# A change to a kernel

A Trainium2 kernel in raw Bass. Each change is traced through the code before it is run; then its result is given, and at the end why.

## The inputs

From the reference program:

~~~python
D_MODEL = 1024
BATCH = 1
SEQ = 256
DEPTH = 2
N_MIXERS = 2
N_GLA_LAYERS = (DEPTH + 1) // 2
N_ATTN_LAYERS = DEPTH // 2
GRID_W = 64
GLA_HEADS = 4
GLA_KEY_DIM = D_MODEL // 2
GLA_VAL_DIM = D_MODEL
GLA_DK = GLA_KEY_DIM // GLA_HEADS
GLA_DV = GLA_VAL_DIM // GLA_HEADS
GLA_GATE_RANK = 16
GLA_GATE_NORMALIZER = 16.0
GLA_CHUNK = 64
GLA_IN_DIM = 2 * GLA_KEY_DIM + 2 * GLA_VAL_DIM + 2 * GLA_GATE_RANK
ATTN_HEAD_DIM = 128
ATTN_Q_HEADS = D_MODEL // ATTN_HEAD_DIM
ATTN_KV_HEADS = 2
ATTN_GROUP = ATTN_Q_HEADS // ATTN_KV_HEADS
ATTN_QKV_DIM = (ATTN_Q_HEADS + 2 * ATTN_KV_HEADS) * ATTN_HEAD_DIM
QUERY_BLOCK = 128
ROPE_THETA = 10000.0
ROPE_PAIRS_PER_AXIS = ATTN_HEAD_DIM // 4
D_FF = 2816
CONV_WIDTH = 3
NORM_EPS = 1e-6
N_A = (DEPTH + 1) // 2
N_B = DEPTH // 2
WIDTH = 3 * D_MODEL // 2
LRU_HEADS = 12
LRU_BLOCK = WIDTH // LRU_HEADS
CONV_A = 4
CONV_B = 3
LRU_C = 8.0
_drawn_inputs = setup_inputs
def setup_inputs(seed=0):
    out = dict(first_inputs(seed))
    for name, value in second_inputs(seed + 1).items():
        if name != "x":
            out[name + "_2"] = value
    return out
def setup_inputs(seed=0):
    import zlib
    import numpy as np
    out = dict(_drawn_inputs(seed))
    spreads = {}
    factors = {'norm_mix': 3.498,
     'norm_ffn': 4.679,
     'gla_norm': 7.648,
     'attn_q_norm': 8.0,
     'attn_k_norm': 8.0,
     'ffn_b_conv': 4.774,
     'norm_g_2': 3.184,
     'a_conv_b_2': 9.587,
     'a_gate_b_2': 33.029,
     'final_g_2': 8.026}
    for name, (base, spread) in spreads.items():
        noise = np.random.default_rng([zlib.crc32(name.encode()), seed]).standard_normal(out[name].shape)
        drawn = base * np.exp(spread * noise) if base else spread * noise
        out[name] = __import__('jax').numpy.asarray(drawn.astype(out[name].dtype))
    for name, factor in factors.items():
        out[name] = (out[name] * factor).astype(out[name].dtype)
    return out
~~~

## The kernel

This version passes the check below. Parts that the changes do not touch are left out, as marked.

~~~python
import math
from contextlib import ExitStack
import numpy as np
import concourse.bass as bass
from concourse import mybir
P = 128
D = 1024
S = 256
T = S // P
KC = D // P
EPS = 1e-6
GLA_HEADS, GLA_DK, GLA_DV, GLA_RANK, CHUNK = 4, 128, 256, 16, 64
GLA_KEYS = GLA_HEADS * GLA_DK
GATE_NORM = 16.0
Q_HEADS, KV_HEADS, HD = 8, 2, 128
# ... lines 16 to 18 left out
LRU_HEADS = WIDTH // P
LRU_C = 8.0
UNIT = 2048
RAW = 3
RING = 6
FFN_ITERS = D_FF // 256
LRU_ITERS = LRU_HEADS // 2
# ... lines 26 to 28 left out
FFN_UNITS = 3 * FFN_ITERS
# ... lines 30 to 32 left out
U_LRU = U_FFN[1] + FFN_UNITS
U_SC = U_LRU + 3 * LRU_ITERS
# ... lines 35 to 38 left out
NORMS = ["mix0", "turn", "ffn0", "mix1", "ffn1", "lru", "sc"]
# ... lines 40 to 42 left out
C_LCONV = C_GB + 2 * GLA_HEADS
C_LGB = C_LCONV + 5 * LRU_HEADS
C_LAM = C_LGB + 2 * LRU_HEADS
C_SCONV = C_LAM + LRU_HEADS
N_PAR = C_SCONV + 3 * SC_ITERS
# ... lines 48 to 50 left out
    g, f, first, full = 0, 0, {}, {}
# ... lines 52 to 56 left out
        first[name], full[name] = g, f + 1
        g, f = g + banks, f + signals
    return first, full
# ... lines 60 to 70 stand in the diff
    return base + k if e == 0 else base + 3 * e - 1 + k
def ffn_unit(base, e, k):
    return up_unit(base, e, k) - (e == FFN_ITERS - 1)
MOVED = {base + FFN_UNITS - 5 + n: base + FFN_UNITS - 5 + m for base in U_FFN for n, m in ((0, 1), (1, 2), (2, 0))}
LRU_UNIT = lru_plan()
BRANCH_BANK, GATE_BANK, HEAD_BANKS = 0, 2, (1, 3)
SCORE_BANKS = [GEN["kv"] % 4, (GEN["kv"] + 1) % 4]
# ... lines 78 to 85 stand in the diff
NTH = {n: i for i, n in enumerate(NORMS)}
HALVES = 2 * T
FRONT = {n: i + 2 * (i > 0) for i, n in enumerate(NORMS)}
HI = {n: (1 + KC) * i - (KC if i else 0) for i, n in enumerate(NORMS)}
LO = KC
WARM = 29
N_CONSTS = 2
COPIES = 3
# ... lines 94 to 100 stand in the diff
ROOTS = ["ffn0", "mix1", "ffn1", "lru", "sc", "final"]
SUMS = {"mix0": 0, "gla": 4, "ffn0": 6, "mix1": 10, "ffn1": 14, "lru": 18, "sc": 22, "final": 26}
class Chain:
    def __init__(self, eng, sem):
        self.eng, self.sem, self.n, self.per, self.i = eng, sem, 0, 0, 0
    def mark(self, ins):
        ins.then_inc(self.sem, 1)
        self.n += 1
    def wait(self):
        self.eng.wait_ge(self.sem, self.n + self.per * self.i)
# ... lines 111 to 115 left out
def two_block_kernel(nc, x_in, stream, par_in, row_in, wr_in, gup_in, gatew_in, rope_in, out):
# ... lines 117 to 119 left out
    with ctx:
        def sem(name):
            return ctx.enter_context(nc.semaphore(name))
# ... lines 123 to 129 left out
        raw = put("raw", [P, RAW, UNIT])
        w_hi = put("w_hi", [P, RING, UNIT], f32r)
        w_lo = put("w_lo", [P, RING, UNIT], f32r)
# ... lines 133 to 135 left out
        par = put("par", [P, N_PAR])
# ... lines 137 to 147 left out
        stat, mean, rstd = (put(n, [P, 20]) for n in ("stat", "mean", "rstd"))
        sp4, sp8, lam_e, lam_s, lam_q, lam_p = (put(n, [P, LRU_HEADS]) for n in ("sp4", "sp8", "lam_e", "lam_s", "lam_q", "lam_p"))
        xn_at = top
        xn = put("xn", [P, T, D])
        a_hi = put("a_hi", [P, 2, 2, S], f32r)
        a_lo = put("a_lo", [P, 2, 2, S], f32r)
# ... lines 154 to 185 left out
        xc, gg, rg, ig, ug, iu = stage(stage_at, gatew_at, *((n, [P, 2, S]) for n in ("xc", "gg", "rg", "ig", "ug", "iu")))
        xb, sgate, su, aa = stage(xn_at, xn_at + 4 * T * D, *((n, [P, 2, S]) for n in ("xb", "sgate", "su", "aa")))
        yy, actl = ig, iu
        pp, ct, sgs, ys, acts = stage(stage_at, gatew_at, *((n, [P, S]) for n in ("pp", "ct", "sgs", "ys", "acts")))
        ring = ctx.enter_context(nc.psum_tensor("ring", [P, 4, 512], f32))
        acc = ctx.enter_context(nc.psum_tensor("acc", [P, T, D], f32))
# ... lines 192 to 194 left out
        bank_done = sem("bank_done")
# ... lines 196 to 198 left out
        raw_loaded = [sem(f"raw_loaded{s}") for s in range(RAW)]
        hi_split = sem("hi_split")
        lo_split = sem("lo_split")
        used = sem("used")
        filled = sem("filled")
        ring_free = sem("ring_free")
        acc_free = [sem(f"acc_free{t}") for t in range(T)]
# ... lines 206 to 214 stand in the diff
        h_lo_ready = sem("h_lo_ready")
        heads_hi_ready = sem("heads_hi_ready")
        made = sem("made")
# ... lines 218 to 223 left out
        gate_ready = sem("gate_ready")
        act_ready = sem("act_ready")
        a_hi_ready, a_lo_ready = sem("a_hi_ready"), sem("a_lo_ready")
# ... lines 227 to 238 left out
        ri_ready, tanh_ready, decay_ready, sqrt_ready = (sem(n) for n in ("ri_ready", "tanh_ready", "decay_ready", "sqrt_ready"))
# ... lines 240 to 242 left out
        branch_free = sem("branch_free")
        conv_ready = sem("conv_ready")
        gate_free = sem("gate_free")
# ... lines 246 to 249 left out
        def turned_at(name, t, kc, n=1):
# ... lines 251 to 269 left out
        def _(sp):
# ... lines 271 to 293 left out
            for base in U_FFN:
                end = base + FFN_UNITS - 5
# ... lines 296 to 377 left out
        def _(act):
            own = Chain(act, act_own)
            def split(u, i=0, half=False):
                n = UNIT // 2 if half else UNIT
                act.wait_ge(raw_loaded[u % RAW], 16 * (u // RAW + 1) + 16 * (RING // RAW) * i)
                if u >= RING:
                    act.wait_ge(used, u - RING + 1 + RING * i)
                nc.scalar.activation(w_hi[:, u % RING, 0:n], raw[:, u % RAW, 0:n], ACT.Copy).then_inc(hi_split, 1)
# ... lines 386 to 388 left out
            def sums(t, name, halves=(0, 1)):
                for half in halves:
                    if name != "mix0":
                        act.wait_ge(*((half_added, T * LAYERS.index(name) + t + 1), (acc_free[t], FREED[name]))[half])
                    at = slice(half * 512, (half + 1) * 512)
                    squared_x = rtmp[:, at] if (name, t) == ("ffn1", 0) else xn[:, t, at]
                    nc.scalar.activation(squared_x, x[:, t, at], ACT.Square, scale=D ** -0.5,
                                         accum_out=stat[:, 2 * t + half:2 * t + half + 1]).then_inc(sumsq, 1)
            def rooted(name, t):
                n = T * ROOTS.index(name) + t
                act.wait_ge(half_ready, n + 1)
                act.wait_ge(sumsq, SUMS[name] + 2 * t + 2)
                nc.scalar.activation(root[:, n:n + 1], stat[:, 2 * t + 1:2 * t + 2], ACT.Sqrt, bias=half_mean[:, t:t + 1]).then_inc(root_ready, 1)
            def root_table(name):
                n = T * len(ROOTS) + ROOTS.index(name)
                nc.scalar.activation(root[:, n:n + 1], ident[:, 0:1], ACT.Sqrt)
            def high(name, t, kc):
                c = C_GAMMA[name] + kc
                return nc.scalar.activation(h_hi[:, kc, t * P:(t + 1) * P], turned_at(name, t, kc), ACT.Copy, scale=par[:, c:c + 1])
            def turned0(name):
                act.wait_ge(x_turned, HALVES * NTH[name] + 2)
                for kc in range(4, KC):
                    last = high(name, 0, kc)
                last.then_inc(h_hi_ready, 1)
            def turned1(name):
                for kc in range(KC):
                    if kc % 4 == 0:
                        act.wait_ge(x_turned, HALVES * NTH[name] + 3 + kc // 4)
                    high(name, 1, kc).then_inc(h_hi_ready, 1)
            def early_boundary(name, u):
                sums(0, name)
                rooted(name, 0)
                sums(1, name, (0,))
                turned0(name)
# ... lines 423 to 438 stand in the diff
                sums(t, "mix0")
            act.wait_ge(consts_loaded, 16 * N_CONSTS)
            nc.scalar.activation(copies(wr_hi), wr[:, :, :].unsqueeze(2).to_broadcast([P, KC, COPIES, 2 * GLA_RANK]),
                                 ACT.Copy).then_inc(wr_hi_ready, 1)
# ... lines 443 to 447 left out
            nc.scalar.activation(lam_e[:, :], lam_p[:, :], ACT.Exp, scale=-1.0).then_inc(lam_ready, 1)
            split(2)
            act.wait_ge(gup_loaded, 16 * COPIES)
            nc.scalar.activation(gup[:, :, :], gup_raw[:, :, :], ACT.Copy).then_inc(gup_hi_ready, 1)
# ... lines 452 to 557 left out
            def squares(t, half):
# ... lines 559 to 567 left out
                at = slice(half * 512, (half + 1) * 512)
                nc.scalar.activation(squared(t)[:, at], acc[:, t, at], ACT.Square).then_inc(sq_ready, 1)
            def exps2(n):
# ... lines 571 to 575 left out
                for k in range(2):
                    h = 2 * j + k
                    nc.scalar.activation(pm[:, n % 2, k, :], ring[:, SCORE_BANKS[n % 2], k * S:(k + 1) * S], ACT.Exp,
                                         bias=nb[:, n % 2, k:k + 1], scale=rstd[:, Q_HEADS * t + h:Q_HEADS * t + h + 1],
# ... lines 580 to 639 left out
            def branch_taken(j):
                act.wait_ge(used, LRU_UNIT["x", j] + 1)
                if j == 0:
                    nc.scalar.activation(xb[:, :, :], ring[:, 0:2, S:2 * S], ACT.Copy).then_inc(branch_crossed, 1)
                else:
                    act.wait_ge(conv_ready, j)
                    nc.scalar.activation(xb[:, :, :], ring[:, BRANCH_BANK, :].rearrange("p (k s) -> p k s", k=2),
                                         ACT.Copy).then_inc(branch_free, 1)
            def gates(e):
                for k in range(2):
                    act.wait_ge(filled, FULL["lru"] + 2 * e + k)
                    for r, buf in ((0, rg), (1, ig)):
                        c = C_LGB + 2 * (2 * e + k) + r
# ... lines 653 to 669 stand in the diff
                    act.wait_ge(sp4_ready, 1)
                for k in range(2):
                    h = 2 * e + k
                    nc.scalar.activation(ug[:, k, :], rg[:, k, :], ACT.Tanh, scale=sp4[:, h:h + 1]).then_inc(tanh_ready, 1)
            def lru_taps(j):
                if j:
                    act.wait_ge(branch_used, j)
                act.wait_ge(branch_free, j + 1)
                for k in range(2):
                    c = C_LCONV + 5 * (2 * j + k)
                    last = nc.scalar.activation(xc[:, k, :], xb[:, k, :], ACT.Identity,
                                                scale=par[:, c + 3:c + 4], bias=par[:, c + 4:c + 5])
                last.then_inc(taps_ready, 1)
            def decays(e):
# ... lines 684 to 693 stand in the diff
                    nc.scalar.activation(gg[:, :, :], ring[:, 2:4, S:2 * S], ACT.Copy).then_inc(gate_crossed, 1)
                    act.wait_ge(gate_summed, 1)
                    gate = gg[:, :, :]
                else:
                    act.wait_ge(gate_free, j)
                    gate = ring[:, GATE_BANK, :].rearrange("p (k s) -> p k s", k=2)
                nc.scalar.activation(sgate[:, :, :], gate, ACT.Sigmoid).then_inc(gate_ready, 1)
            def act_high(e):
                act.wait_ge(act_ready, STEP_LRU + e + 1)
                act.wait_ge(used, LRU_UNIT["d", e - 2] + 1 if e >= 2 else U_LRU)
                nc.scalar.activation(a_hi[:, e % 2, :, :], actl[:, :, :], ACT.Copy).then_inc(a_hi_ready, 1)
            for j in range(LRU_ITERS):
                e, plan = j - 1, LRU_AHEAD[j]
                branch_taken(j)
                if j:
# ... lines 709 to 746 stand in the diff
                crossed(up_unit(U_SC, e, 0) + 1 + 6 * i, 0)
                if splits and not first:
                    split(U_SC + 5 + 3 * e, i, half=sc_half(U_SC + 5 + 3 * e))
                act.wait_ge(pp_ready, e + 1 + 2 * i)
                nc.scalar.activation(ct[:, :], pp[:, :], ACT.Identity, scale=par[:, bass.ds(c + 2, 1)], bias=0.0).then_inc(taps_ready, 1)
# ... lines 752 to 757 left out
                else:
                    act.wait_ge(used, up_unit(U_SC, e, 1) + 1)
                    gate = ring[:, 2, S:2 * S]
                nc.scalar.activation(sgs[:, :], gate, ACT.Silu).then_inc(gate_ready, 1)
                act.wait_ge(act_ready, STEP_SC + e + 1 + 2 * i)
# ... lines 763 to 778 left out
        def _(dve):
            own = Chain(dve, dve_own)
            def split(u, i=0, half=False):
                n = UNIT // 2 if half else UNIT
# ... lines 783 to 803 stand in the diff
                        inverted(name, t)
                else:
                    dve.wait_ge(rms_ready, RMS[name] + t + 1)
                at = slice(half * 512, (half + 1) * 512)
                nc.vector.tensor_scalar(xn[:, t, at], x[:, t, at], rstd[:, t:t + 1], None, ALU.mult).then_inc(xn_ready, 1)
            def front(name, t=0, b=0):
                c = C_GAMMA[name] + 4 * b
                dve.wait_ge(x_turned, HALVES * NTH[name] + 2 * t + b + 1)
                nc.vector.tensor_tensor(h_hi[:, 4 * b:4 * b + 4, t * P:(t + 1) * P],
                                        turned_at(name, t, 4 * b, 4).rearrange("p (k s) -> p k s", k=4),
                                        par[:, c:c + 4].unsqueeze(2).to_broadcast([P, 4, P]), ALU.mult).then_inc(h_front, 1)
# ... lines 815 to 827 left out
            def low_of(name, t, b):
                if (t, b) == (0, 0):
                    dve.wait_ge(h_front, FRONT[name] + 1)
                else:
                    dve.wait_ge(h_hi_ready, HI[name] + 1 + (4 * b + 4 if t else 0))
                for kc in range(4 * b, 4 * b + 4):
                    c = C_GAMMA[name] + kc
                    part = slice(t * P, (t + 1) * P)
                    last = nc.vector.scalar_tensor_tensor(out=h_lo[:, kc, part], in0=turned_at(name, t, kc), scalar=par[:, c:c + 1],
                                                          in1=h_hi[:, kc, part].bitcast(f32), op0=ALU.mult, op1=ALU.subtract)
                    if kc % 2 == 1:
                        last.then_inc(h_lo_ready, 1)
            def residual(layer, units, t, halves=(0, 1)):
                for half in halves:
                    if (t, half) != (T - 1, 1):
                        dve.wait_ge(bank_done, (2 * T - 1) * (layer - 1) + 2 * t + half + 1)
                    else:
                        dve.wait_ge(used, units)
# ... lines 846 to 863 stand in the diff
                for half in range(2):
                    normed(name, 0, half)
                residual(layer, units, 1, (0,))
                front(name)
                low_of(name, 0, 0)
                residual(layer, units, 1, (1,))
                low_of(name, 0, 1)
                for half in range(2):
                    normed(name, 1, half)
# ... lines 873 to 879 stand in the diff
                                        ALU.add).then_inc(summed, 1)
            def two(bank):
# ... lines 882 to 893 left out
            nc.vector.tensor_tensor(copies(wr_lo), wr[:, :, :].unsqueeze(2).to_broadcast([P, KC, COPIES, 2 * GLA_RANK]),
                                    copies(wr_hi).bitcast(f32), ALU.subtract).then_inc(wr_lo_ready, 1)
# ... lines 896 to 956 left out
            for d in range(2):
# ... lines 958 to 962 left out
                for h in range(GLA_HEADS):
                    order = slice(None) if d == 0 else slice(S - 1, None, -1)
# ... lines 965 to 967 left out
            def differences(h):
                for d in range(2):
                    by_chunk = la[:, d, h, :].rearrange("p (c n) -> p c n", n=CHUNK)
                    end = by_chunk[:, :, CHUNK - 1:CHUNK] if d == 0 else by_chunk[:, :, 0:1]
# ... lines 972 to 1014 left out
            for t in range(T):
                dve.wait_ge(rms_ready, RMS["gla"] + t + 1)
                for h in range(GLA_HEADS):
                    at = slice(h * GLA_DV, (h + 1) * GLA_DV)
# ... lines 1019 to 1134 left out
            for t in range(T):
                scale = rstd[:, 16 + t * KV_HEADS:16 + (t + 1) * KV_HEADS].unsqueeze(2).to_broadcast([P, KV_HEADS, HD])
# ... lines 1137 to 1260 left out
            def scanned(e, k):
                own.mark(nc.vector.tensor_tensor_scan(out=yy[:, k, :], data0=aa[:, k, :], data1=iu[:, k, :], initial=0.0,
                                                      op0=ALU.mult, op1=ALU.add))
            def decayed(e):
                dve.wait_ge(branch_used, e + 1)
                dve.wait_ge(decay_ready, 2 * e + 2)
                own.mark(nc.vector.scalar_tensor_tensor(out=iu[:, :, :], in0=aa[:, :, :], scalar=1.0, in1=iu[:, :, :],
                                                        op0=ALU.add, op1=ALU.mult))
                own.wait()
            def recurrence(e):
                decayed(e)
                dve.wait_ge(sqrt_ready, e + 1)
                own.mark(nc.vector.tensor_tensor(iu[:, :, :], su[:, :, :], iu[:, :, :], ALU.mult))
                own.wait()
# ... lines 1275 to 1280 stand in the diff
                if j == 0:
                    dve.wait_ge(gate_crossed, 1)
                    nc.vector.tensor_tensor(gg[:, :, :], ring[:, 2:4, 0:S], gg[:, :, :], ALU.add).then_inc(gate_summed, 1)
                    dve.wait_ge(gate_summed, 1)
                    gate = gg[:, :, :]
                else:
                    dve.wait_ge(act_ready, STEP_LRU + j)
                    gate = two(GATE_BANK)
                dve.wait_ge(gate_ready, STEP_LRU + j + 1)
                nc.vector.tensor_tensor(gg[:, :, :], gate, sgate[:, :, :], ALU.mult).then_inc(gate_free, 1)
            def act_low(e):
                dve.wait_ge(a_hi_ready, STEP_LRU + e + 1)
                nc.vector.tensor_tensor(a_lo[:, e % 2, :, :], actl[:, :, :], a_hi[:, e % 2, :, :].bitcast(f32),
                                        ALU.subtract).then_inc(a_lo_ready, 1)
            for j in range(LRU_ITERS):
                e, plan = j - 1, LRU_AHEAD[j]
# ... lines 1297 to 1341 stand in the diff
                dve.wait_ge(summed, SUM_SC + 2 * e + 1 + 4 * i)
                nc.vector.tensor_tensor(pp[:, :], usum[:, 0, 0, :], usum[:, 0, 1, :], ALU.mult).then_inc(pp_ready, 1)
                if splits:
                    split(U_SC + 4 + 3 * e, i, half=sc_half(U_SC + 4 + 3 * e))
                dve.wait_ge(taps_ready, 2 * STEP_LRU + LRU_ITERS + e + 1 + 2 * i)
# ... lines 1347 to 1349 left out
                own.mark(nc.vector.scalar_tensor_tensor(out=ct[:, 2:S], in0=pp[:, 0:S - 2], scalar=par[:, bass.ds(c, 1)],
                                                        in1=ct[:, 2:S], op0=ALU.mult, op1=ALU.add))
                if splits:
                    summing(SUM_SC + 2 * e + 2 + 4 * i, 1)
# ... lines 1354 to 1364 stand in the diff
                    split(U_SC + 5 + 3 * e, i, half=sc_half(U_SC + 5 + 3 * e))
                dve.wait_ge(a_hi_ready, STEP_SC + e + 1 + 2 * i)
                nc.vector.tensor_tensor(a_lo[:, e % 2, 0, :], acts[:, :], a_hi[:, e % 2, 0, :].bitcast(f32),
                                        ALU.subtract).then_inc(a_lo_ready, 1)
# ... lines 1369 to 1382 left out
            for t in range(T):
                inverted("final", t)
                nc.vector.scalar_tensor_tensor(out=xn[:, t, :], in0=x[:, t, :], scalar=rstd[:, t:t + 1],
                                               in1=row[:, R_FINAL:R_FINAL + D], op0=ALU.mult, op1=ALU.mult).then_inc(out_ready, 1)
        @block.tensor
        def _(pe):
            PARTS = ((0, 0), (0, 1), (1, 0))
            h_parts, w_parts, a_parts = (h_hi, h_lo), (w_hi, w_lo), (a_hi, a_lo)
            def ready(u, i=0):
                pe.wait_ge(lo_split, u + 1 + RING * i)
# ... lines 1393 to 1410 stand in the diff
            def has_high(name, t, kc):
                if t == 1 and name == "mix0":
                    if kc % 4 == 0:
# ... lines 1414 to 1420 left out
            def has_low(name, kc):
                pe.wait_ge(h_lo_ready, LO * NTH[name] + kc + 1)
            def has_low_of(name, t, kc):
                if kc % 2 == 0:
                    pe.wait_ge(h_lo_ready, LO * NTH[name] + 4 * t + kc // 2 + 1)
            def merged(u, k, i=0, done=None):
# ... lines 1427 to 1429 left out
                for f in range(2):
                    for kc in range(KC):
                        lo = kc * 256 + f * P
                        nc.tensor.matmul(ring[:, 2 * k + f, :], w_hi[:, u % RING, lo:lo + P], hh[:, kc, :, :],
                                         start=kc == 0, stop=False, skip_group_check=True)
                    for kc in range(KC):
                        lo = kc * 256 + f * P
# ... lines 1437 to 1443 stand in the diff
                        both = ring[:, 2 * k + f, :].rearrange("p (c s) -> p c s", c=2)[:, :, t * P:(t + 1) * P]
                        last = nc.tensor.matmul(both, w_hi[:, (u + k) % RING, lo:lo + P], hh[:, kc, :, t * P:(t + 1) * P],
                                                start=first, stop=end, skip_group_check=True)
                    return last
                for b in range(2):
# ... lines 1449 to 1455 stand in the diff
                            high_weights(k, kc, 0, first=kc == 0)
                for k in range(2):
                    ready(u + k)
                    for kc in range(KC):
# ... lines 1460 to 1467 left out
                    last.then_inc(used, 1)
            def wide(u, b, i=0, g=None, free=None):
                ready(u, i)
                if free is not None:
                    pe.wait_ge(*free)
                if g is not None:
                    bank(g, i)
                slot = u % RING
                for f in range(2):
                    for kc in range(KC):
                        for n, (a, c) in enumerate(PARTS):
                            lo = kc * 256 + f * P
                            last = nc.tensor.matmul(ring[:, b, f * S:(f + 1) * S], w_parts[a][:, slot, lo:lo + P],
                                                    h_parts[c][:, kc, :], start=kc == 0 and n == 0,
                                                    stop=kc == KC - 1 and n == 2, skip_group_check=True)
                last.then_inc(used, 1)
            def tall(u, lhs, kcs, first, end, i=0, layer_ends=False, tiles=range(T), halves=(0, 1)):
                ready(u, i)
                slot = u % RING
                for t in tiles:
                    for half in halves:
                        for j, kc in enumerate(kcs):
                            for n, (a, c) in enumerate(PARTS):
                                last = nc.tensor.matmul(acc[:, t, half * 512:(half + 1) * 512], lhs(a, kc, t),
                                                        w_parts[c][:, slot, j * D + half * 512:j * D + (half + 1) * 512],
                                                        start=first and j == 0 and n == 0,
                                                        stop=end and j == len(kcs) - 1 and n == 2, skip_group_check=True)
                        if layer_ends and (t, half) != (T - 1, 1):
# ... lines 1496 to 1523 stand in the diff
                for n in range(4):
                    tall(u0 + n, of_h, (2 * n, 2 * n + 1), first=n == 0, end=n == 3)
# ... lines 1526 to 1539 left out
            def product(u, b, a, c):
                for kc in range(KC):
                    if (u, c) == (U_Q, 1):
                        has_low("mix0", kc)
                    for f in range(2):
                        lo = kc * 256 + f * P
                        last = nc.tensor.matmul(ring[:, b, f * S:(f + 1) * S], w_parts[a][:, u % RING, lo:lo + P], h_parts[c][:, kc, :],
                                                start=(kc, f, a, c) == (0, 0, 0, 0), stop=(kc, a) == (KC - 1, 1), skip_group_check=True)
                return last
# ... lines 1549 to 1600 left out
            for t in range(T):
                for h in range(GLA_HEADS):
                    if (t, h) == (0, 0):
                        pe.wait_ge(ring_free, GEN["att"] + 2 * GLA_HEADS)
                    at = slice(h * GLA_DV, (h + 1) * GLA_DV)
                    far = (1 - t) * P
                    nc.tensor.matmul(o_of(t, h), qT[:, h, t * P:(t + 1) * P], v[:, t, at], start=True, stop=False,
                                     skip_group_check=True)
# ... lines 1609 to 1624 left out
            def ffn(n, after):
# ... lines 1626 to 1632 left out
                def down(e, u, i=0, end=False, tiles=range(T), halves=(0, 1)):
                    pe.wait_ge(a_lo_ready, J + e + 1 + 2 * i)
                    tall(u, lambda a, kc, t: a_parts[a][:, e % 2, kc, t * P:(t + 1) * P], (0, 1), (e, i) == (0, 0), end, i,
                         layer_ends=end, tiles=tiles, halves=halves)
# ... lines 1637 to 1815 left out
            def gates(e):
                pe.wait_ge(conv_ready, e + 1)
                if e:
                    pe.wait_ge(ri_ready, 2 * e)
                else:
                    pe.wait_ge(gate_summed, 1)
                for k in range(2):
                    for r in range(2):
                        last = nc.tensor.matmul(ring[:, HEAD_BANKS[k], r * S:(r + 1) * S],
# ... lines 1825 to 1844 stand in the diff
                        wide(up_unit(U_SC, e, k), 2, free=(summed, SUM_SC + 2 * e))
                    else:
                        merged(up_unit(U_SC, e, k), k, i, done=SUM_SC + 2 * e + k - 1 + 4 * i)
# ... lines 1848 to 1855 stand in the diff
                for e in (2, 3):
                    sc_up(e, i)
                    sc_down(e - 1, U_SC + 3 * e + 1, i)
# ... lines 1859 to 1867 left out
def tiles(a, n=P):
    return np.asarray(a).reshape(-1, n).T
def weight_stream(w):
    tile = lambda first, m: list(range(first + m * P, first + (m + 1) * P))
    units = []
    gla = w["gla_w_in"][0]
    for first in (0, GLA_KEYS):
        for n in range(2):
            units.append(wide_unit(gla, list(range(first + 256 * n, first + 256 * (n + 1)))))
    for first in (2 * GLA_KEYS, 2 * GLA_KEYS + D):
# ... lines 1878 to 1893 left out
    lru_in, lru_down = w["a_w_in_2"][0], tall_units(w["a_w_out_2"][0], 256)
    lru = {}
# ... lines 1896 to 1959 left out
~~~

## The check

Each version is built for the chip and then run in the instruction-level simulator with its race detector on. The run must end, and the outputs must be finite and agree with the reference within bounds. A version can fail by a data race, a semaphore race, a deadlock, NaN or inf, wrong values, a read of memory that it has not written, or a refusal by the build. The simulator fills memory that was never written with NaN and refuses most reads of bytes that still belong to an earlier tile.

## Change 1, to the kernel above

~~~diff
--- before.py
+++ after.py
@@ -60,11 +60,13 @@
 GEN, FULL = generations()
 def lru_plan():
     units, u = {}, U_LRU
-    for j in range(LRU_ITERS + 2):
-        for kind, e in (("x", j), ("g", j), ("d", j - 2)):
-            if 0 <= e < LRU_ITERS:
-                units[kind, e] = u
-                u += 1
+    order = [("x", 0), ("g", 0), ("x", 1)]
+    for j in range(1, LRU_ITERS + 2):
+        order += [("x", j + 1), ("g", j), ("d", j - 2)]
+    for kind, e in order:
+        if 0 <= e < LRU_ITERS:
+            units[kind, e] = u
+            u += 1
     assert u == U_SC
     return units
 def up_unit(base, e, k):
@@ -78,8 +80,8 @@
 TURNED_BANKS = [(GEN["kv"] + 2) % 4, (GEN["kv"] + 3) % 4]
 PAIRS = Q_HEADS // 2
 STEPS = T * PAIRS
-LRU_AHEAD = [([5], [6], [7]), ([8], [9], []), ([10], [11], [12]), ([13], [14], [15]), ([16], [17], [18]),
-             ([], [], []), ([], [], [19])]
+LRU_AHEAD = [([5], [6], []), ([7], [8], []), ([9], [10], []), ([11], [12], [13]), ([14], [15], [16]),
+             ([17], [18], [19])]
 LRU_AHEAD = [[[U_LRU + u for u in units] for units in step] for step in LRU_AHEAD]
 FREED = {"ffn0": 1, "mix1": 2, "ao": 3, "ffn1": 4, "lru": 5, "sc": 6, "final": 7}
 LAYERS = ["ffn0", "mix1", "ffn1", "lru", "sc", "final"]
@@ -94,7 +96,7 @@
 RANKS = COPIES * 2 * GLA_RANK
 STEP_FFN = [0, FFN_ITERS]
 STEP_LRU = 2 * FFN_ITERS
-STEP_SC = STEP_LRU + LRU_ITERS + 1
+STEP_SC = STEP_LRU + LRU_ITERS
 SUM_FFN = [0, 2 * FFN_ITERS - 1]
 SUM_SC = 2 * (2 * FFN_ITERS - 1)
 RMS = {"mix0": 0, "gla": 2, "k": 4, "q": 5}
@@ -206,9 +208,8 @@
         sumsq = sem("sumsq")
         head_sumsq = sem("head_sumsq")
         rms_ready = sem("rms_ready")
-        half_ready, root_ready, inverse_ready = sem("half_ready"), sem("root_ready"), sem("inverse_ready")
+        half_ready, root_ready = sem("half_ready"), sem("root_ready")
         xn_ready = sem("xn_ready")
-        xn_front = sem("xn_front")
         x_turned = sem("x_turned")
         h_front = sem("h_front")
         h_hi_ready = sem("h_hi_ready")
@@ -423,16 +424,6 @@
                 sums(1, name, (1,))
                 rooted(name, 1)
                 split(u)
-                turned1(name)
-            def late_boundary(name):
-                sums(0, name)
-                rooted(name, 0)
-                sums(1, name, (0,))
-                act.wait_ge(inverse_ready, 1)
-                nc.scalar.activation(xn[:, 0, 512:D], x[:, 0, 512:D], ACT.Copy, scale=rstd[:, 0:1]).then_inc(xn_front, 1)
-                sums(1, name, (1,))
-                rooted(name, 1)
-                turned0(name)
                 turned1(name)
             for t in range(T):
                 act.wait_ge(x_loaded[t], 16)
@@ -653,17 +644,6 @@
                         last = nc.scalar.activation(buf[:, k, :], ring[:, HEAD_BANKS[k], r * S:(r + 1) * S],
                                                     ACT.Sigmoid, bias=par[:, c:c + 1])
                         own.mark(last) if r == 0 else last.then_inc(ri_ready, 1)
-            def last_gates(e):
-                act.wait_ge(decay_ready, 2 * e)
-                for r, buf in ((0, rg), (1, ig)):
-                    if r:
-                        act.wait_ge(act_ready, STEP_LRU + e)
-                    for k in range(2):
-                        act.wait_ge(filled, FULL["lru"] + 2 * e + k)
-                        c = C_LGB + 2 * (2 * e + k) + r
-                        last = nc.scalar.activation(buf[:, k, :], ring[:, HEAD_BANKS[k], r * S:(r + 1) * S],
-                                                    ACT.Sigmoid, bias=par[:, c:c + 1])
-                        own.mark(last) if r == 0 else last.then_inc(ri_ready, 1)
             def tanhs(e):
                 own.wait()
                 if e == 0:
@@ -684,10 +664,9 @@
                 for k in range(2):
                     h = 2 * e + k
                     nc.scalar.activation(aa[:, k, :], rg[:, k, :], ACT.Exp, scale=sp8[:, h:h + 1]).then_inc(decay_ready, 1)
-            def roots(e, parts=(slice(0, 2),)):
+            def roots(e):
                 act.wait_ge(tanh_ready, 2 * e + 2)
-                for k in parts:
-                    nc.scalar.activation(su[:, k, :], ug[:, k, :], ACT.Sqrt).then_inc(sqrt_ready, 1)
+                nc.scalar.activation(su[:, :, :], ug[:, :, :], ACT.Sqrt).then_inc(sqrt_ready, 1)
             def gated(j):
                 act.wait_ge(used, LRU_UNIT["g", j] + 1)
                 if j == 0:
@@ -709,38 +688,31 @@
                     gates(e)
                     tanhs(e)
                 lru_taps(j)
+                if j == 0:
+                    gated(0)
+                for u in plan[0]:
+                    split(u)
+                if j > 1:
+                    gated(e)
                 if j:
                     decays(e)
                     roots(e)
-                if j < 2:
-                    gated(j)
-                for u in plan[0]:
-                    split(u)
-                if j >= 2:
-                    gated(j)
                 for u in plan[1]:
                     split(u)
-                if j == LRU_ITERS - 1:
-                    last_gates(j)
-                elif j:
+                if j:
                     act_high(e)
                 for u in plan[2]:
                     split(u)
             e = LRU_ITERS - 1
+            gates(e)
             tanhs(e)
             decays(e)
-            roots(e, (0, 1))
-            for plan in LRU_AHEAD[LRU_ITERS]:
-                for u in plan:
-                    split(u)
-            for k in range(2):
-                act.wait_ge(act_ready, STEP_LRU + e + k + 1)
-                if k == 0:
-                    act.wait_ge(used, LRU_UNIT["d", e - 2] + 1)
-                nc.scalar.activation(a_hi[:, e % 2, k, :], actl[:, k, :], ACT.Copy).then_inc(a_hi_ready, 1)
-            late_boundary("sc")
-            for u in range(U_SC + 2, U_SC + 4):
-                split(u)
+            roots(e)
+            gated(e)
+            act_high(e)
+            split(U_SC + 2)
+            root_table("sc")
+            early_boundary("sc", U_SC + 3)
             split(U_SC + 4, half=True)
             def sc_step(e, i=0, splits=3, first=False):
                 c = C_SCONV + 3 * e + 6 * i
@@ -783,21 +755,12 @@
                 dve.wait_ge(hi_split, u + 1 + RING * i)
                 nc.vector.tensor_tensor(w_lo[:, u % RING, 0:n], raw[:, u % RAW, 0:n], w_hi[:, u % RING, 0:n].bitcast(f32),
                                         ALU.subtract).then_inc(lo_split, 1)
-            def split_half(u, half):
-                at = slice(half * UNIT // 2, (half + 1) * UNIT // 2)
-                dve.wait_ge(hi_split, u + 1)
-                last = nc.vector.tensor_tensor(w_lo[:, u % RING, at], raw[:, u % RAW, at], w_hi[:, u % RING, at].bitcast(f32), ALU.subtract)
-                own.mark(last) if half == 0 else last.then_inc(lo_split, 1)
             def inverted(name, t):
                 n = T * ROOTS.index(name) + t
                 dve.wait_ge(root_ready, n + 1)
                 last = nc.vector.reciprocal(rstd[:, t:t + 1], root[:, n:n + 1])
-                if (name, t) == ("sc", 0):
-                    last.then_inc(inverse_ready, 1)
-                    dve.wait_ge(inverse_ready, 1)
-                else:
-                    own.mark(last)
-                    own.wait()
+                own.mark(last)
+                own.wait()
             def normed(name, t, half):
                 if name in ROOTS:
                     if half == 0:
@@ -846,18 +809,6 @@
                     at = slice(half * 512, (half + 1) * 512)
                     nc.vector.tensor_tensor(x[:, t, at], acc[:, t, at], x[:, t, at], ALU.add).then_inc(
                         (half_added, acc_free[t])[half], 1)
-            def late_boundary(layer, units, name):
-                residual(layer, units, 0)
-                residual(layer, units, 1, (0,))
-                normed(name, 0, 0)
-                residual(layer, units, 1, (1,))
-                front(name)
-                low_of(name, 0, 0)
-                for half in range(2):
-                    normed(name, 1, half)
-                low_of(name, 0, 1)
-                for b in range(2):
-                    low_of(name, 1, b)
             def early_boundary(layer, units, name):
                 residual(layer, units, 0)
                 split(units + 2)
@@ -873,7 +824,8 @@
                 split(units + 3)
                 for b in range(2):
                     low_of(name, 1, b)
-                split(units + 4)
+                if name != "sc":
+                    split(units + 4)
             def summing(units, k):
                 dve.wait_ge(cross_ready, units)
                 nc.vector.tensor_tensor(usum[:, k, :, :], ring[:, 2 * k:2 * k + 2, 0:S], usum[:, k, :, :],
@@ -1275,6 +1227,8 @@
                 for k in range(2):
                     scanned(e, k)
                 own.wait()
+                if e == LRU_ITERS - 1:
+                    lru_gate(e)
                 dve.wait_ge(gate_free, e + 1)
                 nc.vector.tensor_tensor(actl[:, :, :], yy[:, :, :], gg[:, :, :], ALU.mult).then_inc(act_ready, 1)
             def lru_gate(j):
@@ -1297,45 +1251,25 @@
                 if j:
                     inputs_gated(e)
                 lru_conv(j)
+                if j == 0:
+                    lru_gate(0)
+                for u in plan[0]:
+                    split(u)
+                if j > 1:
+                    lru_gate(e)
                 if j:
                     recurrence(e)
-                if j < 2:
-                    lru_gate(j)
-                for u in plan[0]:
-                    split(u)
-                if j == LRU_ITERS - 1:
-                    dve.wait_ge(act_ready, STEP_LRU + j)
-                    dve.wait_ge(used, LRU_UNIT["d", e - 2] + 1)
-                    nc.vector.tensor_copy(a_hi[:, e % 2, :, :], actl[:, :, :]).then_inc(a_hi_ready, 1)
-                    act_low(e)
-                if j >= 2:
-                    lru_gate(j)
                 for u in plan[1]:
                     split(u)
-                if 0 < j < LRU_ITERS - 1:
+                if j:
                     act_low(e)
                 for u in plan[2]:
                     split(u)
             e = LRU_ITERS - 1
             inputs_gated(e)
-            decayed(e)
-            for k in range(2):
-                dve.wait_ge(sqrt_ready, e + k + 1)
-                own.mark(nc.vector.tensor_tensor(iu[:, k, :], su[:, k, :], iu[:, k, :], ALU.mult))
-                own.wait()
-                scanned(e, k)
-                own.wait()
-                dve.wait_ge(gate_free, e + 1)
-                nc.vector.tensor_tensor(actl[:, k, :], yy[:, k, :], gg[:, k, :], ALU.mult).then_inc(act_ready, 1)
-            for k in range(2):
-                dve.wait_ge(a_hi_ready, STEP_LRU + e + k + 1)
-                nc.vector.tensor_tensor(a_lo[:, e % 2, k, :], actl[:, k, :], a_hi[:, e % 2, k, :].bitcast(f32),
-                                        ALU.subtract).then_inc(a_lo_ready, 1)
-            split_half(U_SC + 1, 0)
-            late_boundary(5, U_SC, "sc")
-            split_half(U_SC + 1, 1)
-            for u in range(U_SC + 2, U_SC + 4):
-                split(u)
+            recurrence(e)
+            act_low(e)
+            early_boundary(5, U_SC, "sc")
             def sc_step(e, i=0, splits=3):
                 c = C_SCONV + 3 * e + 6 * i
                 summing(SUM_SC + 2 * e + 1 + 4 * i, 0)
@@ -1354,11 +1288,11 @@
                     dve.wait_ge(summed, SUM_SC + 2 * e + 2 + 4 * i)
                     branch = usum[:, 1, 0, :]
                 else:
-                    dve.wait_ge(gate_ready, STEP_SC + e)
+                    dve.wait_ge(gate_ready, STEP_SC + e + 1)
                     branch = ring[:, 2, 0:S]
                 own.wait()
                 own.mark(nc.vector.tensor_tensor(ys[:, :], branch, ct[:, :], ALU.mult))
-                dve.wait_ge(gate_ready, STEP_SC + e + 2 * i)
+                dve.wait_ge(gate_ready, STEP_SC + e + 1 + 2 * i)
                 own.wait()
                 nc.vector.tensor_tensor(acts[:, :], ys[:, :], sgs[:, :], ALU.mult).then_inc(act_ready, 1)
                 if splits:
@@ -1393,18 +1327,10 @@
             def bank(g, i=0):
                 if g >= 4:
                     pe.wait_ge(ring_free, g - 3 + 4 * i)
-            def xn_at_turn(name):
-                split_here = ("sc",)
-                passed = sum(NTH[n] < NTH[name] for n in split_here)
-                return HALVES * NTH[name] - passed, passed + 1 if name in split_here else 0
             def turn(name, t):
                 for kc in range(KC):
                     if kc % 4 == 0:
-                        ready_before, by_act = xn_at_turn(name)
-                        if by_act and (t, kc) == (0, 4):
-                            pe.wait_ge(xn_front, by_act)
-                        else:
-                            pe.wait_ge(xn_ready, ready_before + 2 * t + kc // 4 + (0 if by_act and t else 1))
+                        pe.wait_ge(xn_ready, HALVES * NTH[name] + 2 * t + kc // 4 + 1)
                     last = nc.tensor.transpose(turned_at(name, t, kc), xn[:, t, kc * P:(kc + 1) * P], ident[:, :])
                     if kc % 4 == 3:
                         last.then_inc(x_turned, 1)
@@ -1437,7 +1363,7 @@
                         last = nc.tensor.matmul(ring[:, 2 * k + f, 0:S], w_lo[:, u % RING, lo:lo + P], h_hi[:, kc, :],
                                                 start=False, stop=kc == KC - 1, skip_group_check=True)
                 last.then_inc(used, 1)
-            def first_pair(name, u, turn_at=(1, KC - 2)):
+            def first_pair(name, u):
                 def high_weights(k, kc, t, first=False, end=False):
                     for f in range(2):
                         lo = kc * 256 + f * P
@@ -1449,7 +1375,7 @@
                     for k in range(2):
                         pe.wait_ge(hi_split, u + k + 1)
                         for kc in range(4 * b, 4 * b + 4):
-                            if (k, kc) == turn_at:
+                            if (k, kc) == (1, KC - 2):
                                 turn(name, 1)
                             has_high(name, 0, kc)
                             has_low_of(name, 0, kc)
@@ -1496,28 +1422,6 @@
                             last.then_inc(bank_done, 1)
                 if T - 1 in tiles and 1 in halves:
                     last.then_inc(used, 1)
-            def last_tall(u, slot, high):
-                ready(u)
-                def product(t, half, kc, a, c):
-                    return nc.tensor.matmul(acc[:, t, half * 512:(half + 1) * 512], a_parts[a][:, slot, kc, t * P:(t + 1) * P],
-                                            w_parts[c][:, u % RING, kc * D + half * 512:kc * D + (half + 1) * 512],
-                                            start=False, stop=(kc, a) == (1, 1), skip_group_check=True)
-                for kc in range(2):
-                    pe.wait_ge(a_hi_ready, high + kc + 1)
-                    for half in range(2):
-                        for c in range(2):
-                            product(0, half, kc, 0, c)
-                for t in range(T):
-                    for half in range(2):
-                        for kc in range(2):
-                            if t:
-                                for c in range(2):
-                                    product(t, half, kc, 0, c)
-                            pe.wait_ge(a_lo_ready, high + kc + 1)
-                            last = product(t, half, kc, 1, 0)
-                        if (t, half) != (T - 1, 1):
-                            last.then_inc(bank_done, 1)
-                last.then_inc(used, 1)
             def of_h(a, kc, t):
                 return h_parts[a][:, kc, t * P:(t + 1) * P]
             def project(u0):
@@ -1825,20 +1729,26 @@
                                                 gatew[:, 2 * e + k, r * P:(r + 1) * P], xc[:, k, :],
                                                 start=True, stop=True, skip_group_check=True)
                     last.then_inc(filled, 1)
-            for j in range(LRU_ITERS + 2):
-                if 1 <= j < LRU_ITERS:
-                    wide(LRU_UNIT["x", j], BRANCH_BANK, free=(branch_free, j))
-                    gates(j - 1)
+            def lru_down(e, tiles=range(T), halves=(0, 1)):
+                pe.wait_ge(a_lo_ready, STEP_LRU + e + 1)
+                end = e == LRU_ITERS - 1
+                tall(LRU_UNIT["d", e], lambda a, kc, t: a_parts[a][:, e % 2, kc, t * P:(t + 1) * P], (0, 1), first=e == 0, end=end,
+                     layer_ends=end, tiles=tiles, halves=halves)
+            for j in range(LRU_ITERS):
+                if j + 1 < LRU_ITERS:
+                    wide(LRU_UNIT["x", j + 1], BRANCH_BANK, free=(branch_free, j + 1))
+                gates(j)
+                if j:
                     wide(LRU_UNIT["g", j], GATE_BANK, free=(gate_free, j))
-                if j == LRU_ITERS - 1:
-                    gates(j)
                 if j >= 2:
-                    e = j - 2
-                    if e < LRU_ITERS - 1:
-                        pe.wait_ge(a_lo_ready, STEP_LRU + e + 1)
-                        tall(LRU_UNIT["d", e], lambda a, kc, t: a_parts[a][:, e % 2, kc, t * P:(t + 1) * P], (0, 1), first=e == 0, end=False)
-                    else:
-                        last_tall(LRU_UNIT["d", e], e % 2, STEP_LRU + e)
+                    lru_down(j - 2)
+            e = LRU_ITERS - 1
+            lru_down(e - 1, tiles=(0,))
+            lru_down(e, tiles=(0,))
+            lru_down(e - 1, tiles=(1,))
+            lru_down(e, tiles=(1,), halves=(0,))
+            turn("sc", 0)
+            lru_down(e, tiles=(1,), halves=(1,))
             def sc_up(e, i=0):
                 for k in range(2):
                     if (e, k) == (SC_ITERS - 1, 1):
@@ -1848,8 +1758,7 @@
             def sc_down(e, u, i=0, end=False):
                 pe.wait_ge(a_lo_ready, STEP_SC + e + 1 + 2 * i)
                 tall(u, lambda a, kc, t: a_parts[a][:, e % 2, 0, t * P:(t + 1) * P], (0,), (e, i) == (0, 0), end, i, layer_ends=end)
-            turn("sc", 0)
-            first_pair("sc", U_SC, turn_at=(0, 4))
+            first_pair("sc", U_SC)
             sc_up(1)
             sc_down(0, U_SC + 4)
             with pe.Fori(0, (SC_ITERS - 4) // 2) as i:
~~~

### Trace

1. Diff inventory, in order.
 - `lru_plan`: new unit order.
 - `LRU_AHEAD`: six steps instead of seven.
 - `STEP_SC`: one lower.
 - Semaphores `inverse_ready` and `xn_front` removed.
 - ACT: `late_boundary` and `last_gates` removed, `roots` always whole, loop and tail reordered, `root_table("sc")` plus `early_boundary("sc", U_SC + 3)` added.
 - DVE: `split_half` and `late_boundary` removed, `inverted` simplified, `split(units + 4)` skipped for "sc", `lru_gate(5)` moved into `recurrence`, loop and tail reordered, two `gate_ready` counts raised by one.
 - PE: `turn` counts, `first_pair` default, `last_tall` removed, `lru_down` added, loop and tail reordered, `turn("sc", 0)` moved inside the last down product.

2. Unit order. Relative to U_LRU the plan gives x0=0, g0=1, x1=2, x2=3, g1=4, x3=5, g2=6, d0=7, x4=8, g3=9, d1=10, x5=11, g4=12, d2=13, g5=14, d3=15, d4=16, d5=17. That is 18 units, so the assert holds. x0 and g0 keep places 0 and 1.
 - PE issues x1, gates0; x2, gates1, g1; x3, gates2, g2, d0; x4, gates3, g3, d1; x5, gates4, g4, d2; gates5, g5, d3; then d4 and d5. This is the unit order.
 - In the tail d4 raises `used` only with `tiles=(1,)`, and d5 only with tile 1 half 1, by `if T - 1 in tiles and 1 in halves`. `used` therefore stays in unit order.
 - The host's packing lines are left out. The printed part names a dict `lru` and nothing contradicts the plan.

3. Does the ring of six weight slots deadlock? A split of u waits `used >= u - 5`, so unit u-6 must be finished.
 - j=0 splits 5 and 6: unit 0 is done, since `gated(0)` waited for g0.
 - j=1: 7 and 8 need units 1 and 2; x1 was awaited by `branch_taken(1)`.
 - j=2: 10 needs unit 4 (g1), awaited by `gated(1)` just before.
 - j=3: 13 needs d0; PE issues it in its trip 2, fed by `act_low(0)` of DVE trip 1.
 - j=4: 15 needs g3, awaited by `gated(3)`; 16 needs d1, fed by `act_low(1)` of DVE trip 2.
 - j=5: 18 needs g4, awaited by `gated(4)`; 19 needs d2, fed by trip 3.
 - U_SC+2, +3, +4 need g5, d3, d4, all issued before d5's last half.
 No cycle appears. ACT and DVE split the same list in the same order, 5 to 19, then U_SC+2, +3, and +4 as a half in DVE's `sc_step`.

4. Do PE and the other engines wait in a circle around the gate product?
 - PE's g_j waits `gate_free` j, which is `lru_gate(j-1)` in DVE trip j.
 - For j > 1 that needs ACT's `gated(j-1)` in trip j, which needs g_{j-1} from PE trip j-1.
 - `gates(j)` on PE needs `conv_ready` j+1, given in DVE trip j, and `ri_ready` 2j, given by ACT `gates(j-1)` in ACT trip j.
 - Neither needs g_j.
 - For e=5, `lru_gate(5)` inside `recurrence` waits `gate_ready` STEP_LRU+6. ACT reaches `gated(5)` after `roots(5)`, and DVE has already passed `sqrt_ready` 6. The order agrees on both sides.

5. Are aliased buffers overwritten? `yy, actl = ig, iu`.
 - ACT `gates(e)` writes `ig`. It comes after `act_high(e-1)`, whose `act_ready` STEP_LRU+e shows that the multiply reading `yy` has finished. The tail's `gates(5)` follows `act_high(4)`, so the special late gates are not needed.
 - DVE rewrites `iu` in the next trip after `act_low(e)`, which waited `a_hi_ready`, hence after ACT read `actl`.
 - `gg` is rewritten by `lru_gate(e)`, which for e > 0 waits `act_ready` STEP_LRU+e, after its last reader.
 - `sgate` is rewritten only after `gate_free` e.
 - `a_hi` slot 1 for e=5 waits `used` past d3, its last reader.

6. PSUM: GATE_BANK 2 is read by ACT, then by DVE after `gate_ready` (at j = 0 after `gate_crossed`), and rewritten after `gate_free`. Head banks 1 and 3 are rewritten after `ri_ready`. Bank 0 is rewritten after `branch_free`. The Trainium skill's PSUM page says two engines on one bank and quadrant at once raise an error; these waits keep them apart.

7. Counters. LRU now gives six increments each of `act_ready`, `gate_ready`, `a_hi_ready` and `a_lo_ready`, so STEP_SC = 28.
 - Before, `act_ready` gave seven and `gate_ready` six, which explains the old `STEP_SC + e`. Old 29+e equals new 28+e+1. Closed.
 - `sqrt_ready` now gives six, and `recurrence` waits e+1.
 - `xn_ready` gets four per name with "sc" entirely on DVE, so `HALVES * NTH[name] + 2 * t + kc // 4 + 1` is exact.

8. The sc boundary. d5 tile 0 raises `bank_done` twice and (1,0) raises it a third time.
 - DVE residual 0 proceeds, and its `split(U_SC+2)` is fed by ACT before the boundary.
 - ACT's `sums(0)` and `rooted` need only `half_added`, `acc_free[0]` and `half_ready`. DVE then norms tile 0.
 - PE's `turn("sc", 0)` waits for that, with only d5's last half behind it. Residual (1,1) waits `used` = U_SC and comes later on DVE. ACT runs `turned0` before `sums(1, (1,))`, so `low_of(0,1)` is not held up.
 - Turning tile 1 at (1,6) of `first_pair` needs normed tile 1, which depends only on tile 0's parts. No cycle.

9. Does the turn overwrite live partial sums? The body of `turned_at` is left out. `first_pair` fills all four ring banks before turning tile 1, so the turned data must sit outside them; `acc[:, t, :]` holds exactly 1024 columns. Tile 0 of acc has been read by the residual before `xn_ready`, and d5's remaining half goes to a bank of tile 1. Clearing accumulate bits there touches other banks only. d4 and d5 on tile 0 are both complete by then.

10. xn shares bytes with `xb`, `sgate`, `su`, `aa`. `sums` writes xn after `half_added`, which follows `bank_done` of d5, which follows `act_low(5)` and so the waited reads of aa, su and sgate. Ordered.

11. `root_table("sc")` writes column 12+4 = 16 of `root` from `ident`. The declaration of `root` is left out; the index formula reserves one column per name of ROOTS. No other root column is touched.

12. Weighing. The riskiest new access is `turn("sc", 0)` between d5's halves. It is closed by `pe.wait_ge(xn_ready, HALVES * NTH[name] + 2 * t + kc // 4 + 1)` together with DVE's residual order. Counts, slots and aliases agree through the last trip, so the forecast is that the version passes; what remains open lies in unseen lines.

Verdict before the run: it passes the check (chance of passing: 87 in 100).

### Result

The version passed the check. It also gave the right result on a Trainium2 chip.

## Why change 1 passed

A near version deadlocked:

~~~text
DeadlockException: Deadlock detected!
simulate(): machine quiescent with 9 timeline(s) still parked — deadlock:
  Core 0: DVE waits for ACT, ACT waits for DVE.
  The program has branches, so an instruction said to be still to come may never run.
  Core 0: DVE is stuck at I-3195 (TensorTensor, kernel.py:1301): a_hi_ready (Sem147) is 28 and must be >= 30. ACT I-1560 (Activation, kernel.py:736) would add 1, but comes 1 instruction after I-1559, where ACT is stuck; 5 more instructions would add to it.
[cut]
~~~

From that version to this one:

~~~diff
--- before.py
+++ after.py
@@ -97,5 +97,5 @@
 STEP_FFN = [0, FFN_ITERS]
 STEP_LRU = 2 * FFN_ITERS
-STEP_SC = STEP_LRU + LRU_ITERS + 1
+STEP_SC = STEP_LRU + LRU_ITERS
 SUM_FFN = [0, 2 * FFN_ITERS - 1]
 SUM_SC = 2 * (2 * FFN_ITERS - 1)
@@ -1289,9 +1289,9 @@
                     branch = usum[:, 1, 0, :]
                 else:
-                    dve.wait_ge(gate_ready, STEP_SC + e)
+                    dve.wait_ge(gate_ready, STEP_SC + e + 1)
                     branch = ring[:, 2, 0:S]
                 own.wait()
                 own.mark(nc.vector.tensor_tensor(ys[:, :], branch, ct[:, :], ALU.mult))
-                dve.wait_ge(gate_ready, STEP_SC + e + 2 * i)
+                dve.wait_ge(gate_ready, STEP_SC + e + 1 + 2 * i)
                 own.wait()
                 nc.vector.tensor_tensor(acts[:, :], ys[:, :], sgs[:, :], ALU.mult).then_inc(act_ready, 1)
~~~

The place most easily broken is the shared base `STEP_SC`. `FFN_ITERS` is 11, so `STEP_LRU` is 22. The old tail made `act_ready` and `a_hi_ready` rise seven times in the LRU part: five whole steps and two halves. `gate_ready` rose six times. Hence the old base of 29, and a `gate_ready` wait without the `+ 1`.

The change removes the two-half tail. `recurrence` and `act_high` now run six times, so both counters end at 28. `STEP_SC = STEP_LRU + LRU_ITERS` is 28.

The near version kept 29. Its DVE waits for `STEP_SC + e + 1`, which is 30 at e = 0, in `dve.wait_ge(a_hi_ready, STEP_SC + e + 1 + 2 * i)`. The message shows `a_hi_ready` at 28 needing 30. ACT's I-1560 would add one but follows I-1559, where ACT is stuck. Its wait is cut from the message. It is likely `act.wait_ge(act_ready, STEP_SC + e + 1 + 2 * i)`, asking for 30 when DVE's first `acts` product has brought it to 29.

With 28 both first waits ask for 29, which the first short-convolution step reaches. The `gate_ready` waits gain `+ 1` because that counter's required value is unchanged: 29 + e. The rule comes from the code: a wait's number must count up to the increment it needs, and must not exceed the increments that can come while it is still waiting. The simulator run and the chip run both passed.

The trace in hindsight. Step 7 decided it, with correct counts: six increments each, base 28.

Step 8 is false: normed tile 1 "depends only on tile 0's parts". It needs tile 1's sums and root, and `residual(layer, units, 1, (1,))` waits on `used`. No cycle follows, since `first_pair` comes after that half. Also false there: `sums(0)` and `rooted` "need only" three semaphores; `rooted` also waits `sumsq`, which ACT raises itself.

Step 4's "`lru_gate(j-1)` in DVE trip j" fails at j = 1: `lru_gate(0)` is in trip 0. Step 6's "rewritten after `ri_ready`" fails for e = 0, which waits `gate_summed`.

Steps 2, 9 and 11 rested on left-out lines: host packing, `turned_at` and the size of `root`. The pass shows no failure from them.

To carry over. When a change alters how many increments one stage gives a semaphore that later stages wait on by a shared base constant, recount each such semaphore separately and recompute the first wait after that stage.
